# A change to a kernel

A Trainium2 kernel in Tile for eight cores. Each change is traced through the code before it is run; then its result is given, and at the end why.

## The inputs

From the reference program:

~~~python
D_MODEL = 2048
BATCH = 1
SEQ = 512
DEPTH = 2
MIX_WIDTH = D_MODEL
EPS = 1e-6
BLOCK = 128
NEG = -1e30
SWA_WIDTH = MIX_WIDTH // 2
SWA_HEAD_DIM = 64
SWA_Q_HEADS = SWA_WIDTH // SWA_HEAD_DIM
SWA_KV_HEADS = 2
SWA_GROUP = SWA_Q_HEADS // SWA_KV_HEADS
WINDOW = 128
MLA_WIDTH = MIX_WIDTH - SWA_WIDTH
MLA_V_DIM = 128
MLA_HEADS = MLA_WIDTH // MLA_V_DIM
MLA_NOPE_DIM = 128
MLA_ROPE_DIM = 64
MLA_QK_DIM = MLA_NOPE_DIM + MLA_ROPE_DIM
Q_LORA_RANK = 384
KV_LORA_RANK = 256
ROPE_THETA = 10000.0
A_Q = SWA_Q_HEADS * SWA_HEAD_DIM
A_KV = SWA_KV_HEADS * SWA_HEAD_DIM
A_GATE = SWA_WIDTH
B_GATE = MLA_WIDTH
IN_WIDTH = A_Q + 2 * A_KV + A_GATE + Q_LORA_RANK + KV_LORA_RANK + MLA_ROPE_DIM + B_GATE
DEPTH_2 = 1
N_META = 16
SB_HEADS = 8
SB_HEAD_DIM = D_MODEL // 16
SB_WIDTH = SB_HEADS * SB_HEAD_DIM
POOL_WINDOWS = (2, 4, 8, 16)
POOL_GROUPS = len(POOL_WINDOWS)
POOL_WIDTH = D_MODEL // 2
POOL_GROUP_DIM = POOL_WIDTH // POOL_GROUPS
Q_BLOCK = 128
RMS_EPS = 1e-6
def setup_float32(seed=0):
    out = dict(first_inputs(seed))
    for name, value in second_inputs(seed + 1).items():
        if name != "x":
            out[name + "_2"] = value
    return out
def setup_float32(seed=0):
    import zlib
    import numpy as np
    out = dict(_drawn_inputs(seed))
    spreads = {}
    factors = {'attn_norm_g': 6.916,
     'swa_sinks': 3.745,
     'q_a_norm_g': 8.0,
     'kv_a_norm_g': 8.0,
     'meta_tokens_2': 4.388,
     'norm_gain_2': 5.622,
     'final_gain_2': 2.845}
    for name, (base, spread) in spreads.items():
        noise = np.random.default_rng([zlib.crc32(name.encode()), seed]).standard_normal(out[name].shape)
        drawn = base * np.exp(spread * noise) if base else spread * noise
        out[name] = __import__('jax').numpy.asarray(drawn.astype(out[name].dtype))
    for name, factor in factors.items():
        out[name] = (out[name] * factor).astype(out[name].dtype)
    return out
def setup_inputs():
    return {k: jnp.asarray(v).astype(jnp.bfloat16) for k, v in setup_float32(0).items()}
~~~

## The kernel

This version passes the check below. Parts that the changes do not touch are left out, as marked.

~~~python
import numpy as np
import concourse.bass as bass
from concourse import mybir
BF = mybir.dt.bfloat16
F16 = mybir.dt.float16
F32 = mybir.dt.float32
I16 = mybir.dt.int16
AF = mybir.ActivationFunctionType
OP = mybir.AluOpType
AX = mybir.AxisListType
DBG = None
GROUPS = [list(range(8))]
S = 512
NEG = -1e30
XS = 2.0 ** -6
YS = 2.0 ** -6
def input_shard_spec():
    return {}
def _tables():
    p = np.arange(128)
    core = np.zeros((8, 128, 16), np.float32)
    selk = np.zeros((8, 128, 192), np.float16)
# ... lines 23 to 54 left out
    ident = np.eye(128, dtype=np.float32)
# ... lines 56 to 60 left out
def kernel(tc, ins, outs):
    nc = tc.nc
    out = outs[0]
    T = {k: nc.inline_tensor(v, name="tbl_" + k) for k, v in _tables().items()}
    pid = nc.sync.partition_id()
    V, A, PE, G, SY = nc.vector, nc.scalar, nc.tensor, nc.gpsimd, nc.sync
    ds = bass.ds
    grow = (pid * 128) & 768
    def dump(name, ap):
        if DBG is None:
            return
        t = nc.dram_tensor("dbg_" + name, list(ap.shape), ap.dtype)
        nc.sync.dma_start(out=t[:], in_=ap)
        DBG.append("dbg_" + name)
    from contextlib import ExitStack
    es = ExitStack()
    with es:
        cp = es.enter_context(tc.tile_pool(name="const", bufs=1))
        wp = es.enter_context(tc.tile_pool(name="wts", bufs=1))
        bp = es.enter_context(tc.tile_pool(name="big", bufs=3))
        kp = es.enter_context(tc.tile_pool(name="keep", bufs=1))
        wk = es.enter_context(tc.tile_pool(name="work", bufs=2))
        wk8 = es.enter_context(tc.tile_pool(name="work8", bufs=7))
        wk4 = es.enter_context(tc.tile_pool(name="work4", bufs=10))
        sm = es.enter_context(tc.tile_pool(name="small", bufs=4))
        pacc = es.enter_context(tc.tile_pool(name="pacc", bufs=3, space=bass.MemoryType.PSUM))
        psc = es.enter_context(tc.tile_pool(name="psc", bufs=2, space=bass.MemoryType.PSUM))
        ppt = es.enter_context(tc.tile_pool(name="ppt", bufs=2, space=bass.MemoryType.PSUM))
        py = es.enter_context(tc.tile_pool(name="py", bufs=1, space=bass.MemoryType.PSUM))
        def acc_tile():
            return pacc.tile([128, 512], F32, name="acc")
        def sc_tile():
            return psc.tile([128, 512], F32, name="sc")
        def big_tile(shape, dt):
            n = 1
            for d in shape[1:]:
                n *= d
            return bp.tile(shape, dt, name="big")
        x = ins["x"][0]
        pg = nc.gpsimd.partition_id()
        im = cp.tile([128, 256], F32, name="im")
        A.dma_start(out=im[:, 0:128], in_=T["im"][:, 0:128])
        rows0 = cp.tile([26, 128], BF, name="rows0")
        A.dma_start(out=rows0[0:16, :], in_=ins["attn_norm_g"][0].rearrange("(s p) -> s p", p=128))
        A.dma_start(out=rows0[16:22, :], in_=ins["q_a_norm_g"].rearrange("l (s p) -> (l s) p", p=128))
        A.dma_start(out=rows0[22:26, :], in_=ins["kv_a_norm_g"].rearrange("l (s p) -> (l s) p", p=128))
        xn = big_tile([128, 4, 2048], BF)
        xr = x.rearrange("(t p) c -> p t c", p=128)
        def load_x(c):
            SY.dma_start(out=xn[:, :, 512 * c:512 * (c + 1)], in_=xr[:, :, 512 * c:512 * (c + 1)])
        def after(inst, pre):
            if pre is not None:
                tc.add_manual_dep(inst.ins, pre.ins.name,
                                  mybir.DependencyInfo(mybir.DependencyClass.Sync, mybir.DependencyReason.DATA),
                                  reason="hold prefetch")
        def wtile(name, src, ncol, nk=16, pre=None):
            t = wp.tile([128, nk, ncol], BF, name=name)
            after(SY.dma_start(out=t[:], in_=src.rearrange("(k p) c -> p k c", p=128)), pre)
            return t
        w_in = ins["w_in"]
        W = {}
        def load_sh(l, pre=None):
            off = ((pid * 128 + 1280) & 2047) + 1024
            W["sh", l] = wtile("w_sh%d" % l, w_in[l][:, ds(off, 128)], 128, pre=pre)
        def load_qa(l, pre=None):
            W["qa", l] = wtile("w_qa%d" % l, w_in[l][:, ds(pid * 128, 128)], 128, pre=pre)
        def load_b(l, pre=None):
            wq = wp.tile([128, 3, 256], BF, name="w_qb%d" % l)
            src = ins["w_q_b"][l].rearrange("(k p) c -> p k c", p=128)
            after(SY.dma_start(out=wq[:, :, 0:192], in_=src[:, :, ds(pid * 192, 192)]), pre)
            V.tensor_copy(wq[:, :, 192:224], wq[:, :, 160:192])
            V.tensor_copy(wq[:, :, 224:256], wq[:, :, 128:160])
            W["qb", l] = wq
            W["kvb", l] = wtile("w_kvb%d" % l, ins["w_kv_b"][l][:, ds(pid * 256, 256)], 256, 2, pre=pre)
        def load_ga(l, pre=None):
            W["ga", l] = wtile("w_ga%d" % l, w_in[l][:, ds(pid * 128 + 1280, 128)], 128, pre=pre)
        def load_gb(l, pre=None):
            W["gb", l] = wtile("w_gb%d" % l, w_in[l][:, ds(pid * 128 + 3008, 128)], 128, pre=pre)
        def load_out(l, pre=None):
            W["out", l] = wtile("w_out%d" % l, ins["w_out"][l][:, ds(pid * 256, 256)], 256, pre=pre)
# ... lines 141 to 143 left out
        core = cp.tile([128, 16], F32, name="core")
# ... lines 145 to 147 left out
        selk = cp.tile([128, 192], F16, name="selk")
        SY.dma_start(out=selk[:], in_=T["selk"][ds(pid, 1), :, :].rearrange("o p c -> (o p) c"))
        dup = cp.tile([128, 256], F16, name="dup")
        SY.dma_start(out=dup[:], in_=T["dup"][:])
        rows = cp.tile([32, 128], BF, name="rows")
        vrow = cp.tile([1, 520], BF, name="vrow")
        tmpc = kp.tile([128, 2, 512], F32, name="xnew0")
        swat = tmpc[:, 0, :].rearrange("p (a k) -> p a k", a=2)
        rope = cp.tile([128, 3, S], F32, name="rope")
        xo = kp.tile([128, 4, 256], BF, name="xo")
        V.memset(rows[:], 0.0)
        def rows_load(lo, src):
            G.dma_start(out=rows[lo:lo + src.shape[0], :], in_=src)
# ... lines 161 to 163 left out
        G.dma_start(out=vrow[:, 512:516].rearrange("o (l a) -> o l a", l=2), in_=ins["swa_sinks"][:, ds(pg * 2, 2)].unsqueeze(0))
# ... lines 165 to 169 left out
        G.dma_start(out=vrow[:, 0:256], in_=ins["final_norm_g"][ds(pg * 256, 256)].unsqueeze(0))
        G.dma_start(out=vrow[:, 256:512], in_=ins["final_gain_2"][ds(pg * 256, 256)].unsqueeze(0))
        SY.dma_start(out=rope[:], in_=T["rope"][:].rearrange("a p s -> p a s"))
        load_ga(0)
        def loads_consts(pre):
            after(SY.dma_start(out=tmpc[:, 1, 0:256], in_=T["im"][:, 128:384]), pre)
            after(SY.dma_start(out=swat, in_=T["swa"][:]), pre)
            after(SY.dma_start(out=im[:, 128:256], in_=T["im"][:, 384:512]), pre)
            load_gb(0, pre)
        def loads_mid0(pre):
            after(SY.dma_start(out=xo[:], in_=xr[:, :, ds(pid * 256, 256)]), pre)
            load_out(0, pre)
            load_sh(1, pre)
            load_qa(1, pre)
            load_b(1, pre)
            load_ga(1, pre)
            load_gb(1, pre)
            load_out(1, pre)
            load_u(pre)
        w2 = ins["w_in_2"][0]
        B = {}
        def wtile2(name, off, ncol, pre=None):
            return wtile(name, w2[:, ds(off, ncol)], ncol, pre=pre)
        def load_u(pre):
            B["u"] = wtile2("w_u2", grow + 4096, 256, pre)
            w_pw = wp.tile([128, 2, 128], BF, name="w_pw")
            after(SY.dma_start(out=w_pw[:], in_=ins["pool_w_2"][0].rearrange("g r d -> (g r) d")
                               [ds(grow, 256), ds((pid & 1) * 128, 128)].rearrange("(k p) d -> p k d", p=128)), pre)
            B["pw"] = w_pw
        def loads_mid1(pre):
            B["k"] = wtile2("w_qa0", pid * 128 + 1024, 128, pre)
            B["v"] = wtile2("w_ga0", pid * 128 + 2048, 128, pre)
            B["q"] = wtile2("w_sh0", pid * 128, 128, pre)
            B["ga"] = wtile2("w_gb0", pid * 128 + 3072, 128, pre)
            B["gp"] = wtile2("w_sh1", pid * 128 + 5120, 128, pre)
            B["mp"] = wtile2("w_mp2", pid * 256 + 8192, 256, pre)
        def loads_late(pre):
            B["ma"] = wtile2("w_out0", pid * 256 + 6144, 256, pre)
            B["pu"] = wtile("w_ga1", ins["w_pool_up_2"][0][:, ds(pid * 256, 256)], 256, 8, pre)
            B["au"] = wtile("w_qa1", ins["w_attn_up_2"][0][:, ds(pid * 256, 256)], 256, 8, pre)
            B["o"] = wtile("w_out1", ins["w_out_2"][0][:, ds(pid * 256, 256)], 256, pre=pre)
        ident = im[:, 0:128]
        identb = cp.tile([128, 128], BF, name="identb")
        V.tensor_copy(identb[:], im[:, 0:128])
        identh = cp.tile([128, 128], F16, name="identh")
        V.tensor_copy(identh[:], im[:, 0:128])
        onesf = cp.tile([128, 128], F32, name="onesf")
        V.memset(onesf[:], 1.0)
        zerof = cp.tile([128, 1], F32, name="zerof")
        V.memset(zerof[:], 0.0)
        warm = cp.tile([128, 512], BF, name="warm")
        V.memset(warm[:], 0.0)
        onesb = cp.tile([1, 128], BF, name="onesb")
        V.memset(onesb[:], 1.0)
        mhalf = cp.tile([128, 8], F32, name="mhalf")
        G.memset(mhalf[:], -0.5)
        pw_ = psc.tile([128, 512], F32, name="sc")
        for i in range(14):
            PE.matmul(pw_[:], warm[:, 0:128], warm[:], start=True, stop=True)
        cols = cp.tile([128, 26], F32, name="cols")
        cols2 = cp.tile([128, 32], F32, name="cols2")
        pt = psc.tile([128, 26], BF, name="sc")
        PE.transpose(pt[:], rows0[:], identb[0:26, 0:26])
        V.tensor_copy(cols[:], pt[:])
        def order(inst, pre):
            tc.add_manual_dep(inst.ins, pre.ins.name,
                              mybir.DependencyInfo(mybir.DependencyClass.NoSync, mybir.DependencyReason.DATA),
                              reason="queue order")
        gq = {l: cp.tile([128, 1], F32, name="gq%d" % l) for l in range(2)}
        vb = cp.tile([128, 520], F32, name="vb")
        gown1 = cp.tile([128, 2], F32, name="gown1")
        gown2 = cp.tile([128, 2], F32, name="gown2")
        swab = cp.tile([128, 2, 256], F32, name="swab")
        g2col = cp.tile([128, 2, 2], F32, name="g2col")
        maskb = cp.tile([128, 256], BF, name="maskb")
        for l in range(2):
            t = sm.tile([128, 6], F32, name="gtmp")
# ... lines 247 to 250 left out
        def late_consts():
            pt = psc.tile([128, 32], BF, name="sc")
# ... lines 253 to 263 left out
        def late_consts2():
            for a in range(2):
                V.scalar_tensor_tensor(swab[:, a, :], in0=swat[:, 0, :], scalar=core[:, a:a + 1], in1=swat[:, 1, :],
                                       op0=OP.mult, op1=OP.add)
            V.tensor_copy(maskb[:], tmpc[:, 1, 0:256])
        def rsqrt4(dst, src, scale, eps):
            t = sm.tile([128, 4], F32, name="rs_t")
            V.tensor_scalar(t[:], src, scale, eps, op0=OP.mult, op1=OP.add)
            G.tensor_tensor(dst, t[:], mhalf[:, 0:4], op=OP.pow)
        def bcast4(name, rs4, mul=1.0, pre=None):
            dg = wk8.tile([128, 4, 128], F32, name="w2")
            for t in range(4):
                i_ = V.tensor_scalar(dg[:, t, :], ident, rs4[:, t:t + 1], mul, op0=OP.mult, op1=OP.mult)
                if t == 0 and pre is not None:
                    order(i_, pre)
            pb = sc_tile()
            PE.matmul(pb[:], onesf[:], dg[:].rearrange("p t j -> p (t j)"), start=True, stop=True)
            bc = kp.tile([128, 512], F32, name=name)
            A.copy(bc[:], pb[:])
            return bc
        def tok_sums(dst, sqs, pre=None, rhs=None):
            rhs = rhs or [onesf[:, 0:1]] * len(sqs)
            w = rhs[0].shape[1]
            ps_ = psc.tile([128, 4 * w], F32, name="sc")
            n = len(sqs)
            for t in range(4):
                for i, sq in enumerate(sqs):
                    mm = PE.matmul(ps_[:, t * w:(t + 1) * w], sq[:, t * 128:(t + 1) * 128], rhs[i], start=(i == 0), stop=(i == n - 1))
                    if pre is not None:
                        order(mm, pre)
                        pre = None
            V.tensor_copy(dst, ps_[:])
            return mm
        def keep_warm(n, pre):
            ps_ = psc.tile([128, 512], F32, name="sc")
            for i in range(n):
                mm = PE.matmul(ps_[:], identb[:], warm[:], start=True, stop=True)
                if i == 0 and pre is not None:
                    order(mm, pre)
        def scaled(w, hi, lo, loeng, pre=None):
            for c in range(4):
                k = slice(4 * c, 4 * c + 4)
                g = cols[:, k].unsqueeze(2).to_broadcast([128, 4, 128])
                if lo is None:
                    i_ = G.tensor_tensor(hi[:, k, :], w[:, k, :], g, op=OP.mult)
                    if c == 0:
                        order(i_, pre)
                    continue
                t = wk8.tile([128, 4, 128], F32, name="w2")
                G.tensor_tensor(t[:], w[:, k, :], g, op=OP.mult)
                i_ = A.copy(hi[:, k, :], t[:])
                loeng.tensor_tensor(lo[:, k, :], t[:], hi[:, k, :], op=OP.subtract)
                yield i_
        wsc = [wp.tile([128, 16, 256], F16, name=n) for n in ("w_out1", "w_u2", "w_mp2")]
# ... lines 318 to 321 left out
        for s in range(16):
            tp = pacc.tile([128, 512], BF, name="acc")
# ... lines 324 to 326 left out
        ss0 = kp.tile([128, 4, 4], F32, name="ss0")
        rse0 = kp.tile([128, 4], F32, name="rse0")
        sqi = []
        for c in range(4):
            for t in range(4):
                junk = wk4.tile([128, 512], BF, name="w1")
# ... lines 333 to 342 left out
        def x_stats():
            ssum0 = sm.tile([128, 4], F32, name="ssum0")
            V.reduce_sum(ssum0[:], ss0[:], axis=AX.X)
            rsqrt4(rse0[:], ssum0[:], 1.0 / 2048, 1e-6)
            return bcast4("bc", rse0)
        xres = kp.tile([128, 2, 512], F32, name="xres0")
        def own_x():
            for m in range(2):
                tp = psc.tile([128, 512], BF, name="sc")
                for t in range(4):
                    PE.transpose(tp[:, t * 128:(t + 1) * 128], xo[:, t, m * 128:(m + 1) * 128], identb[:])
                A.copy(xres[:, m, :], tp[:])
        def mm_unit(acc, pairs, first=True, last=True):
            n = len(pairs)
            for i, (w, r) in enumerate(pairs):
                mm = PE.matmul(acc, w, r, start=(first and i == 0), stop=(last and i == n - 1))
            return mm
        def split_unit(acc, pairs, n0, mid):
            mm = mm_unit(acc, pairs[:n0], True, False)
            r = mid(mm)
            mm_unit(acc, pairs[n0:], False, True)
            return r
        def gate_in(acc, bc):
            h = wk8.tile([128, 512], F32, name="w2")
            V.tensor_mul(h[:], acc[:], bc[:])
            return h
        def gate_out(h, name):
            t = wk8.tile([128, 512], F32, name="w2")
            A.activation(t[:], h[:], AF.Tanh, scale=0.5)
            g = kp.tile([128, 512], F32, name=name)
            V.scalar_tensor_tensor(g[:], in0=t[:], scalar=1.0, in1=h[:], op0=OP.add, op1=OP.mult)
            return g
        def gate(acc, bc, name):
            return gate_out(gate_in(acc, bc), name)
        def transpose_p(P_, nblk, src_w=128):
            pt = ppt.tile([128, nblk, 128], F16, name="pt")
            for i in range(nblk):
                PE.transpose(pt[:, i, :], P_[i], identh[:])
            o = wk4.tile([128, 4, 128], F16, name="w1")
            V.tensor_copy(o[:, 0:nblk, :], pt[:])
            return o
        def layer(l, units, rse, make_bc, dual, xres, gown, last):
# ... lines 385 to 387 left out
            mine = kp.tile([128, nh], F16, name="mine_c")
# ... lines 389 to 392 left out
            sq = wk8.tile([128, 512], F32, name="w2")
            A.activation(sq[:], acc[:], AF.Square)
            msum = kp.tile([128, 4], F32, name="msum")
# ... lines 396 to 399 left out
            esum = kp.tile([128, 8, 4], F32, name="esum")
            with tc.collective(replica_groups=GROUPS, shared_outs=[ec[:], esum[:]], sems=np_ + 1) as cc:
# ... lines 402 to 404 left out
                for a in range(np_):
                    cc.wait_inc(cc.sems[a], inc[a], acquire=[ec[:, a, :, :]])
                cc.wait_inc(cc.sems[np_], i2, acquire=[esum[:]])
            if l == 0:
                loads_consts(lastmm)
            bc = make_bc()
            qdt = F32 if dual else F16
            qa = kp.tile([128, 512], qdt, name="qa")
            V.scalar_tensor_tensor(qa[:], in0=acc[:], scalar=0.125, in1=bc[:], op0=OP.mult, op1=OP.mult)
            def slot(s, part):
                return ec[:, part, s, :]
# ... lines 416 to 419 left out
            for j in range(2):
                r = wk8.tile([128, 512], F32, name="w2")
# ... lines 422 to 427 left out
            rw = kp.tile([128, 2, 4], F32, name="rw")
            for j, w_ in enumerate((384, 256)):
                V.scalar_tensor_tensor(rw[:, j, :], in0=rse[:], scalar=1.0 / w_, in1=rse[:], op0=OP.mult, op1=OP.mult)
            lat = kp.tile([128, 2, 4], F32, name="lat")
# ... lines 432 to 436 left out
            lat_end = G.tensor_tensor(lat[:], lat[:], rse[:].unsqueeze(1).to_broadcast([128, 2, 4]), op=OP.mult)
            rkv = lat[:, 1, :]
            qs = kp.tile([128, 4], F32, name="qs")
            G.tensor_scalar(qs[:], lat[:, 0, :], 192.0 ** -0.5, None, op0=OP.mult)
            nqs = kp.tile([128, 4], F32, name="nqs")
            lat_end = G.tensor_scalar(nqs[:], lat[:, 0, :], -(192.0 ** -0.5), None, op0=OP.mult)
            if l == 0:
                list(scaled(W["ga", 0][:], H0["ga"], None, None, lat_end))
                list(scaled(W["gb", 0][:], H0["gb"], None, None, lat_end))
            acc = acc_tile()
            first = PE.matmul(acc[:], selk[:, 0:128], slot(6, 0), start=True, stop=not dual)
# ... lines 448 to 453 left out
            ka = kp.tile([128, 512], qdt, name="ka")
            V.tensor_mul(ka[:], acc[:], bc[:])
            pv = psc.tile([128, 4, 64], F32, name="sc")
            for t in range(4):
                PE.matmul(pv[:, t, :], slot(7, 0)[:, t * 128:(t + 1) * 128], selk[:, 128:192], start=True, stop=True)
            va = kp.tile([128, 4, 64], F16, name="va")
# ... lines 460 to 462 left out
            ysw = kp.tile([128, 512], F16, name="ysw")
            sink = vb[:, 512 + 2 * l:514 + 2 * l]
            swa_p = []
            for n in range(4):
                k0 = 0 if n else 128
                sc = wk8.tile([128, 2, 257], F32, name="w2")
                V.tensor_copy(sc[:, :, 256:257], sink.unsqueeze(2))
                mx = sm.tile([128, 2], F32, name="mx")
                for a in range(2):
                    pscr = psc.tile([128, 256], F32, name="sc")
# ... lines 473 to 476 left out
                nm = sm.tile([128, 2], F32, name="nm")
                V.tensor_scalar(nm[:], mx[:], -1.0, None, op0=OP.mult)
                P_ = wk4.tile([128, 2, 264], F16, name="w1")
                su = sm.tile([128, 2], F32, name="su")
# ... lines 481 to 486 left out
            qn = kp.tile([128, 512], qdt, name="qn")
# ... lines 488 to 490 left out
            qr = kp.tile([128, 512], qdt, name="qr")
# ... lines 492 to 494 left out
            k1c = wk8.tile([128, 512], F32, name="w2")
# ... lines 496 to 498 left out
            kr = kp.tile([128, 512], qdt, name="kr")
            k2c = wk8.tile([128, 512], F32, name="w2")
            k2i = V.tensor_mul(k2c[:], k2[:], rb[1][:])
            G.tensor_tensor(kr[:], k1c[:], k2c[:], op=OP.add)
            bkv = bcast4("bkv", rkv, 1.0, k2i)
            acc = acc_tile()
            mm_unit(acc[:], [(wkv[:, k, 0:128], slot(3 + k, a)) for a in parts for k in range(2)])
            kn = kp.tile([128, 512], qdt, name="kn")
            V.tensor_mul(kn[:], acc[:], bkv[:])
            pv = sc_tile()
            vm = kp.tile([128, 4, 128], F16, name="vm")
# ... lines 510 to 516 left out
            ypa = py.tile([128, 512], F32, name="yps")
            for n, k0, P_, su in swa_p:
                rc = sm.tile([128, 2], F32, name="rc")
# ... lines 520 to 529 left out
            yml = kp.tile([128, 512], F16, name="yml")
            mla_p = []
            for i in range(4):
# ... lines 533 to 538 left out
                mx = sm.tile([128, 1], F32, name="mmx")
                V.reduce_max(mx[:], pscr[:, 0:w_], axis=AX.X)
                V.tensor_mul(mx[:], mx[:], nqs[:, i:i + 1])
                P_ = wk4.tile([128, 512], F16, name="w1")
                su = sm.tile([128, 1], F32, name="msu")
                A.activation(P_[:, 0:w_], pscr[:, 0:w_], AF.Exp, bias=mx[:], scale=qs[:, i:i + 1], accum_out=su[:])
                mla_p.append((i, w_, q_, P_, su))
            if l == 0:
                acc = acc_tile()
                mm_unit(acc[:], units("ga", False))
                ga = gate(acc, bc, "gga")
            if l == 1:
                ga = gate_out(gah, "gga")
            V.scalar_tensor_tensor(ysw[:], in0=ypa[:], scalar=YS, in1=ga[:], op0=OP.mult, op1=OP.mult)
            yps = py.tile([128, 512], F32, name="yps")
            for i, w_, q_, P_, su in mla_p:
                rc = sm.tile([128, 1], F32, name="mrc")
# ... lines 556 to 558 left out
                for kb in range(i + 1):
                    PE.matmul(yps[:, q_], vm[:, kb, :], pt[:, kb, :], start=(kb == 0), stop=(kb == i))
            acc = acc_tile()
            mm_unit(acc[:], units("gb", False))
            gb = gate(acc, bc, "ggb")
            V.scalar_tensor_tensor(yml[:], in0=yps[:], scalar=YS, in1=gb[:], op0=OP.mult, op1=OP.mult)
            if l == 0:
                own_x()
            else:
                meta_mm()
            ey = big_tile([128, 2, 8, 512], F16)
            with tc.collective(replica_groups=GROUPS, shared_outs=[ey[:]], sems=2) as cc:
                i0 = cc.remote_dma_broadcast_einops(ey[:, 0, :, :], ysw[:], remote_sem=cc.sems[0], repeat="R p f -> S p R f")
                i1 = cc.remote_dma_broadcast_einops(ey[:, 1, :, :], yml[:], remote_sem=cc.sems[1], repeat="R p f -> S p R f")
                cc.wait_inc(cc.sems[0], i0, acquire=[ey[:, 0, :, :]])
                cc.wait_inc(cc.sems[1], i1, acquire=[ey[:, 1, :, :]])
            wo = W["out", l]
            xnew = kp.tile([128, 2, 512], F32, name="xnew%d" % l)
            ns = 8 if last else 4
            mx_ = [kp.tile([128, 528], F16, name="mx%d" % m)[:, 0:512] for m in range(2)]
            msum = kp.tile([128, ns], F32, name="msum2")
            accs = [acc_tile(), acc_tile()]
            for h in range(2):
                for m in range(2):
                    lastmm = mm_unit(accs[m][:], [(wo[:, 8 * h + s, 128 * m:128 * m + 128], ey[:, h, s, :]) for s in range(8)],
                            first=(h == 0), last=(h == 1))
            sqs = []
            for m in range(2):
                V.scalar_tensor_tensor(xnew[:, m, :], in0=accs[m][:], scalar=0.5 / YS, in1=xres[:, m, :], op0=OP.mult, op1=OP.add)
                A.activation(mx_[m], xnew[:, m, :], AF.Copy, scale=gown[:, m:m + 1])
                sq = wk8.tile([128, 512], F32, name="w2")
                A.activation(sq[:], xnew[:, m, :], AF.Square)
                sqs.append(sq[:])
            keep_warm(14, lastmm)
            tok_sums(msum[:], sqs, None, [g2col[:, m, :] for m in range(2)] if last else None)
            ex = big_tile([128, 2, 8, 512], F16)
            e2 = kp.tile([128, 8, ns], F32, name="e2")
            with tc.collective(replica_groups=GROUPS, shared_outs=[ex[:], e2[:]], sems=3) as cc:
                inc = [cc.remote_dma_broadcast_einops(ex[:, m, :, :], mx_[m], remote_sem=cc.sems[m], repeat="R p f -> S p R f")
                       for m in range(2)]
                i2 = cc.remote_dma_broadcast_einops(e2[:], msum[:], remote_sem=cc.sems[2], repeat="R p f -> S p R f")
                for m in range(2):
                    cc.wait_inc(cc.sems[m], inc[m], acquire=[ex[:, m, :, :]])
                cc.wait_inc(cc.sems[2], i2, acquire=[e2[:]])
            hi2 = [(2 * s + m, ex[:, m, s, :]) for m in range(2) for s in range(8)]
            return xnew, hi2, e2
        def gathered_sum(e2, j=0, n=1):
            t = sm.tile([128, 4], F32, name="gsum")
            V.reduce_sum(t[:], e2[:].rearrange("p s (t j) -> p j t s", j=n)[:, j], axis=AX.X)
            return t
        def units0(name, use_lo):
            p_ = [(H0[name][:, k, :], xT[:, k, :]) for k in range(16)]
            if use_lo:
                p_ += [(L0[name][:, k, :], xT[:, k, :]) for k in range(16)]
            return p_
        hmt = kp.tile([128, 16, 16], F16, name="hmt")
        def meta():
            mtt = kp.tile([128, 4, 256], BF, name="xo")
            mt, hm = mtt[:, 0, :], mtt[:, 1, :].bitcast(F16)
            SY.dma_start(out=mt, in_=ins["meta_tokens_2"].rearrange("t (c f) -> (t c) f", c=8))
            mst = kp.tile([128, 2], F32, name="mst")
            junk = wk4.tile([128, 512], BF, name="w1")
            V.tensor_tensor_reduce(junk[:, 0:256], mt, mt, 1.0, 0.0, OP.mult, OP.add, mst[:, 0:1])
            pm = psc.tile([128, 1], F32, name="sc")
            PE.matmul(pm[:], im[:, 128:256], mst[:, 0:1], start=True, stop=True)
            V.tensor_scalar(mst[:, 1:2], pm[:], 1.0 / 2048, 1e-6, op0=OP.mult, op1=OP.add)
            G.tensor_tensor(mst[:, 1:2], mst[:, 1:2], mhalf[:, 0:1], op=OP.pow)
            V.tensor_scalar(hm, mt, mst[:, 1:2], None, op0=OP.mult)
            pm = psc.tile([128, 2, 128], F16, name="sc")
            for h in range(2):
                PE.transpose(pm[:, h, :], hm[:, h * 128:(h + 1) * 128], identh[:])
            for h in range(2):
                V.tensor_mul(hmt.rearrange("p (c h) t -> p h c t", h=2)[:, h],
                             pm[:, h, :].rearrange("p (t c) -> p c t", c=8),
                             cols2[:, 0:16].rearrange("p (c h) -> p h c", h=2)[:, h].unsqueeze(2).to_broadcast([128, 8, 16]))
        kmeta = kp.tile([128, 16], F16, name="kmeta")
        umeta = kp.tile([128, 16], F32, name="umeta")
        vmeta = kp.tile([16, 128], F16, name="vmeta")
        def combine():
            wc = B["u"][:].bitcast(F16)[:, :, 0:128]
            B["wc"] = wc
            for c in range(4):
                uT = wk8.tile([128, 2, 512], BF, name="w2")
                for j in range(2):
                    pt = ppt.tile([128, 4, 128], BF, name="pt")
# ... lines 644 to 650 left out
        def meta_mm():
            wc = B["wc"]
            pmm = psc.tile([128, 2, 16], F32, name="sc")
            for j, w_ in enumerate((B["k"][:], wc)):
                mm_unit(pmm[:, j, :], [(w_[:, s, :], hmt[:, s, :]) for s in range(16)])
            V.tensor_copy(kmeta[:], pmm[:, 0, :])
            V.tensor_copy(umeta[:], pmm[:, 1, :])
            pvm = psc.tile([16, 128], F32, name="sc")
            mm_unit(pvm[:], [(hmt[:, s, :], B["v"][:, s, :]) for s in range(16)])
            V.tensor_copy(vmeta[:], pvm[:])
        x1, hi1, e1 = layer(0, units0, rse0, x_stats, True, xres, gown1, False)
        dump("x1", x1[:])
        rse1 = kp.tile([128, 4], F32, name="rse1")
        def bc_1():
            rsqrt4(rse1[:], gathered_sum(e1)[:], 1.0 / 2048, 1e-6)
            V.tensor_scalar(rse1[:], rse1[:], 1.0 / XS, None, op0=OP.mult)
            return bcast4("bc", rse1)
        def units1(name, use_lo):
            return [(W[name, 1][:, k, :], r) for k, r in hi1]
        x2, hi2, e1 = layer(1, units1, rse1, bc_1, False, x1, gown2, True)
        dump("x2", x2[:])
        hsr = kp.tile([128, 4, 256], F32, name="xnew0")
        for t in range(4):
            pt = psc.tile([128, 256], F32, name="sc")
            for m in range(2):
                PE.transpose(pt[:, m * 128:(m + 1) * 128], x2[:, m, t * 128:(t + 1) * 128], ident)
            V.tensor_mul(hsr[:, t, :], pt[:], vb[:, 0:256])
        r1 = kp.tile([128, 4], F32, name="r1")
        rsqrt4(r1[:], gathered_sum(e1, 0, 2)[:], 1.0 / 2048, 1e-6)
        g2s = gathered_sum(e1, 1, 2)
        rt = sm.tile([128, 4], F32, name="rt")
        V.tensor_mul(rt[:], g2s[:], r1[:])
        V.tensor_mul(rt[:], rt[:], r1[:])
        r2 = kp.tile([128, 4], F32, name="r2")
        rsqrt4(r2[:], rt[:], 1.0 / 2048, 1e-6)
        r12 = kp.tile([128, 4], F32, name="r12")
        V.tensor_mul(r12[:], r1[:], r2[:])
        bc2 = bcast4("bc", r12, 1.0 / XS)
        def gate2(acc, bc, name):
            h = wk8.tile([128, 512], F32, name="w2")
            V.tensor_mul(h[:], acc[:], bc[:])
            t = wk8.tile([128, 512], F32, name="w2")
            A.activation(t[:], h[:], AF.Sigmoid)
            g = kp.tile([128, 512], F32, name=name)
            V.tensor_mul(g[:], t[:], h[:])
            return g
        kT = kp.tile([128, 528], F16, name="mx1")
        V.tensor_copy(kT[:, 0:16], kmeta[:])
        mixed = kp.tile([128, 528], F32, name="mine_c")
        V.tensor_copy(mixed[:, 0:16], umeta[:])
        wc = B["wc"]
        def unit2(w_, hook=None):
            acc = acc_tile()
            lastmm = mm_unit(acc[:], [(w_[:, k, :], r) for k, r in hi2])
            if hook:
                hook(lastmm)
            return acc
        qT = kp.tile([128, 512], F16, name="ysw")
        acc = unit2(B["q"][:], loads_late)
        V.scalar_tensor_tensor(qT[:], in0=acc[:], scalar=128.0 ** -0.5, in1=bc2[:], op0=OP.mult, op1=OP.mult)
        acc = unit2(B["k"][:])
        V.tensor_mul(kT[:, 16:528], acc[:], bc2[:])
        vT = kp.tile([128, 512], F16, name="yml")
        acc = unit2(B["v"][:])
        V.tensor_mul(vT[:], acc[:], bc2[:])
        pt = ppt.tile([128, 4, 128], F16, name="pt")
        for t in range(4):
            PE.transpose(pt[:, t, :], vT[:, t * 128:(t + 1) * 128], identh[:])
        v2 = kp.tile([128, 4, 128], F16, name="vm")
        A.copy(v2[:], pt[:])
        Ps = []
        for i in range(4):
# ... lines 723 to 725 left out
            zm = ppt.tile([128, 16], F32, name="pt")
# ... lines 727 to 729 left out
            om = kp.tile([128, 528], F32, name=("qn", "qr", "kr", "kn")[i])
# ... lines 731 to 733 left out
            P_ = wk8.tile([128, 532], F32, name="w2")
# ... lines 735 to 738 left out
        oT = py.tile([128, 512], F32, name="yps")
        for i in range(4):
            w_ = 128 * (i + 1) + 16
            q_ = slice(i * 128, (i + 1) * 128)
            a_ = wk4.tile([128, 528], F16, name="w1")
            V.tensor_sub(a_[:, 0:w_], Ps[i][:, 1:w_ + 1], Ps[i][:, 0:w_])
            ptm = ppt.tile([16, 128], F16, name="pt")
            PE.transpose(ptm[:], a_[:, 0:16], identh[:])
            am = wk.tile([16, 128], F16, name="sb_am")
# ... lines 748 to 752 left out
        acc = unit2(wc)
        V.tensor_mul(mixed[:, 16:528], acc[:], bc2[:])
        s1 = wk8.tile([128, 532], F32, name="w2")
        V.tensor_add(s1[:, 1:528], mixed[:, 1:528], mixed[:, 0:527])
        s2 = wk8.tile([128, 532], F32, name="w2")
        V.scalar_tensor_tensor(s2[:, 3:528], in0=s1[:, 1:526], scalar=core[:, 8:9], in1=s1[:, 3:528], op0=OP.mult, op1=OP.add)
        s3 = wk8.tile([128, 532], F32, name="w2")
        V.scalar_tensor_tensor(s3[:, 7:528], in0=s2[:, 3:524], scalar=core[:, 9:10], in1=s2[:, 7:528], op0=OP.mult, op1=OP.add)
        s4 = wk8.tile([128, 532], F32, name="w2")
        V.scalar_tensor_tensor(s4[:, 16:528], in0=s3[:, 8:520], scalar=core[:, 10:11], in1=s3[:, 16:528], op0=OP.mult, op1=OP.add)
        pl = wk8.tile([128, 512], F32, name="w2")
        V.scalar_tensor_tensor(pl[:], in0=s4[:, 16:528], scalar=core[:, 11:12], in1=mixed[:, 16:528], op0=OP.mult, op1=OP.subtract)
        acc = unit2(B["gp"][:])
        gp = gate2(acc, bc2, "gga")
        psc5 = kp.tile([128, 1], F32, name="psc5")
        V.tensor_scalar(psc5[:], cols2[:, 22:23], YS, None, op0=OP.mult)
        opl = kp.tile([128, 512], F16, name="opl")
        V.scalar_tensor_tensor(opl[:], in0=pl[:], scalar=psc5[:], in1=gp[:], op0=OP.mult, op1=OP.mult)
        acc = unit2(B["ga"][:])
        ga2 = gate2(acc, bc2, "ggb")
        oat = kp.tile([128, 512], F16, name="xo")
        V.scalar_tensor_tensor(oat[:], in0=oT[:], scalar=YS, in1=ga2[:], op0=OP.mult, op1=OP.mult)
        eo = big_tile([128, 2, 8, 512], F16)
        with tc.collective(replica_groups=GROUPS, shared_outs=[eo[:]], sems=2) as cc:
            i0 = cc.remote_dma_broadcast_einops(eo[:, 0, :, :], opl[:], remote_sem=cc.sems[0], repeat="R p f -> S p R f")
            i1 = cc.remote_dma_broadcast_einops(eo[:, 1, :, :], oat[:], remote_sem=cc.sems[1], repeat="R p f -> S p R f")
            cc.wait_inc(cc.sems[0], i0, acquire=[eo[:, 0, :, :]])
            cc.wait_inc(cc.sems[1], i1, acquire=[eo[:, 1, :, :]])
        for t in range(4):
            G.tensor_scalar(hsr[:, t, :], hsr[:, t, :], r1[:, t:t + 1], None, op0=OP.mult)
        em = []
        for p_, (t0, t1) in enumerate(((0, 384), (384, 512))):
            n = t1 - t0
            sg = {}
            for nm_ in ("mp", "ma"):
                for m in range(2):
                    acc = acc_tile()
                    mm_unit(acc[:, 0:n], [(B[nm_][:, k, 128 * m:128 * m + 128], r[:, t0:t1]) for k, r in hi2])
                    g = kp.tile([128, 512], F32, name={"mp0": "ka", "mp1": "qa", "ma0": "qn", "ma1": "kn"}["%s%d" % (nm_, m)])
# ... lines 792 to 794 left out
            mg = wk8.tile([128, 2, n], F16, name="w2")
            tps = []
            for m in range(2):
                acc = acc_tile()
                mm_unit(acc[:, 0:n], [(B["pu"][:, s, 128 * m:128 * m + 128], eo[:, 0, s, t0:t1]) for s in range(8)])
                t = wk8.tile([128, 512], F32, name="w2")
                V.tensor_mul(t[:, 0:n], acc[:, 0:n], sg["mp", m][:, 0:n])
                tps.append(t)
            for m in range(2):
                acc = acc_tile()
                mm_unit(acc[:, 0:n], [(B["au"][:, s, 128 * m:128 * m + 128], eo[:, 1, s, t0:t1]) for s in range(8)])
                t = wk8.tile([128, 512], F32, name="w2")
# ... lines 807 to 809 left out
            with tc.collective(replica_groups=GROUPS, shared_outs=[e[:]], sems=1) as cc:
                inc = cc.remote_dma_broadcast_einops(e[:].rearrange("p s m n -> p s (m n)"), mg[:].rearrange("p m n -> p (m n)"),
                                                     remote_sem=cc.sems[0], repeat="R p f -> S p R f")
                cc.wait_inc(cc.sems[0], inc, acquire=[e[:]])
            em.append(e)
        fin = [wk4.tile([128, 258], I16, name="w1") for t in range(4)]
        eft = big_tile([128, 4, 8, 258], I16)
        fo = big_tile([128, 4, 8, 256], BF)
        def final_part(t):
            e, o_ = (em[0], t * 128) if t < 3 else (em[1], 0)
            acc = pacc.tile([128, 256], F32, name="acc")
            mm_unit(acc[:], [(e[:, s, m, o_:o_ + 128], B["o"][:, 2 * s + m, :]) for m in range(2) for s in range(8)])
            hs = wk8.tile([128, 256], F32, name="w2")
            V.scalar_tensor_tensor(hs[:], in0=acc[:], scalar=1.0 / YS, in1=hsr[:, t, :], op0=OP.mult, op1=OP.add)
            junk = wk8.tile([128, 256], F32, name="w2")
            A.activation(junk[:], hs[:], AF.Square, accum_out=fin[t][:, 256:258].bitcast(F32))
            V.scalar_tensor_tensor(fin[t][:, 0:256].bitcast(F16), in0=hs[:], scalar=XS, in1=vb[:, 256:512], op0=OP.mult, op1=OP.mult)
        def final_out(t):
            ef = eft[:, t, :, :]
            fs = sm.tile([128, 1], F32, name="fs")
            V.reduce_sum(fs[:], ef[:, :, 256:258].bitcast(F32).rearrange("p r o -> p o r"), axis=AX.X)
            V.tensor_scalar(fs[:], fs[:], XS * XS / 2048, 1e-6 * XS * XS, op0=OP.mult, op1=OP.add)
            fr = sm.tile([128, 1], F32, name="fr")
            G.tensor_tensor(fr[:], fs[:], mhalf[:, 0:1], op=OP.pow)
            V.tensor_scalar(fo[:, t, 0:6, :], ef[:, 0:6, 0:256].bitcast(F16), fr[:], None, op0=OP.mult)
            A.activation(fo[:, t, 6:8, :], ef[:, 6:8, 0:256].bitcast(F16), AF.Copy, scale=fr[:])
            SY.dma_start(out=out[0, t * 128:(t + 1) * 128, :], in_=fo[:, t, :, :].rearrange("p r c -> p (r c)"))
        def send(cc, t):
            return cc.remote_dma_broadcast_einops(eft[:, t, :, :], fin[t][:], remote_sem=cc.sems[t], repeat="R p f -> S p R f")
        with tc.collective(replica_groups=GROUPS, shared_outs=[eft[:]], sems=4) as cc:
            inc = []
            for t in range(3):
                final_part(t)
                inc.append(send(cc, t))
            cc.wait_inc(cc.sems[0], inc[0], acquire=[eft[:, 0, :, :]])
            final_out(0)
            final_part(3)
            inc.append(send(cc, 3))
            for t in range(1, 4):
                cc.wait_inc(cc.sems[t], inc[t], acquire=[eft[:, t, :, :]])
        for t in range(1, 4):
            final_out(t)
~~~

## The check

Each version is built for the chip and then run in the instruction-level simulator with its race detector on. The run must end, and the outputs must be finite and agree with the reference within bounds. A version can fail by a data race, a semaphore race, a deadlock, NaN or inf, wrong values, a read of memory that it has not written, or a refusal by the build. The simulator fills memory that was never written with NaN and refuses most reads of bytes that still belong to an earlier tile. Tile gives a tile its slot at its first write; tiles of one tag take their slots in the order in which the code first writes them, while other ready work may be reordered; a deadlock over slots is found when the kernel is built.

## Change 1, to the kernel above

~~~diff
--- before.py
+++ after.py
@@ -294,8 +294,7 @@
                         pre = None
             V.tensor_copy(dst, ps_[:])
             return mm
-        def keep_warm(n, pre):
-            ps_ = psc.tile([128, 512], F32, name="sc")
+        def warm_mm(ps_, n, pre=None):
             for i in range(n):
                 mm = PE.matmul(ps_[:], identb[:], warm[:], start=True, stop=True)
                 if i == 0 and pre is not None:
@@ -366,11 +365,15 @@
             h = wk8.tile([128, 512], F32, name="w2")
             V.tensor_mul(h[:], acc[:], bc[:])
             return h
-        def gate_out(h, name):
+        def gate_out(h, name, on_pool=False):
             t = wk8.tile([128, 512], F32, name="w2")
             A.activation(t[:], h[:], AF.Tanh, scale=0.5)
             g = kp.tile([128, 512], F32, name=name)
-            V.scalar_tensor_tensor(g[:], in0=t[:], scalar=1.0, in1=h[:], op0=OP.add, op1=OP.mult)
+            if on_pool:
+                G.tensor_tensor(t[:], t[:], h[:], op=OP.mult)
+                G.tensor_tensor(g[:], t[:], h[:], op=OP.add)
+            else:
+                V.scalar_tensor_tensor(g[:], in0=t[:], scalar=1.0, in1=h[:], op0=OP.add, op1=OP.mult)
             return g
         def gate(acc, bc, name):
             return gate_out(gate_in(acc, bc), name)
@@ -439,6 +442,8 @@
             qs = kp.tile([128, 4], F32, name="qs")
             G.tensor_scalar(qs[:], lat[:, 0, :], 192.0 ** -0.5, None, op0=OP.mult)
             nqs = kp.tile([128, 4], F32, name="nqs")
+            dgk = wk8.tile([128, 4, 128], F32, name="w2")
+            G.tensor_tensor(dgk[:], ident.unsqueeze(1).to_broadcast([128, 4, 128]), rkv.unsqueeze(2).to_broadcast([128, 4, 128]), op=OP.mult)
             lat_end = G.tensor_scalar(nqs[:], lat[:, 0, :], -(192.0 ** -0.5), None, op0=OP.mult)
             if l == 0:
                 list(scaled(W["ga", 0][:], H0["ga"], None, None, lat_end))
@@ -466,7 +471,7 @@
             for n in range(4):
                 k0 = 0 if n else 128
                 sc = wk8.tile([128, 2, 257], F32, name="w2")
-                V.tensor_copy(sc[:, :, 256:257], sink.unsqueeze(2))
+                G.tensor_copy(sc[:, :, 256:257], sink.unsqueeze(2))
                 mx = sm.tile([128, 2], F32, name="mx")
                 for a in range(2):
                     pscr = psc.tile([128, 256], F32, name="sc")
@@ -500,7 +505,10 @@
             k2c = wk8.tile([128, 512], F32, name="w2")
             k2i = V.tensor_mul(k2c[:], k2[:], rb[1][:])
             G.tensor_tensor(kr[:], k1c[:], k2c[:], op=OP.add)
-            bkv = bcast4("bkv", rkv, 1.0, k2i)
+            pb = sc_tile()
+            PE.matmul(pb[:], onesf[:], dgk[:].rearrange("p t j -> p (t j)"), start=True, stop=True)
+            bkv = kp.tile([128, 512], F32, name="bkv")
+            A.copy(bkv[:], pb[:])
             acc = acc_tile()
             mm_unit(acc[:], [(wkv[:, k, 0:128], slot(3 + k, a)) for a in parts for k in range(2)])
             kn = kp.tile([128, 512], qdt, name="kn")
@@ -548,7 +556,7 @@
                 mm_unit(acc[:], units("ga", False))
                 ga = gate(acc, bc, "gga")
             if l == 1:
-                ga = gate_out(gah, "gga")
+                ga = gate_out(gah, "gga", True)
             V.scalar_tensor_tensor(ysw[:], in0=ypa[:], scalar=YS, in1=ga[:], op0=OP.mult, op1=OP.mult)
             yps = py.tile([128, 512], F32, name="yps")
             for i, w_, q_, P_, su in mla_p:
@@ -561,35 +569,49 @@
             acc = acc_tile()
             mm_unit(acc[:], units("gb", False))
             gb = gate(acc, bc, "ggb")
-            V.scalar_tensor_tensor(yml[:], in0=yps[:], scalar=YS, in1=gb[:], op0=OP.mult, op1=OP.mult)
+            for c0 in (0, 256):
+                V.scalar_tensor_tensor(yml[:, c0:c0 + 256], in0=yps[:, c0:c0 + 256], scalar=YS, in1=gb[:, c0:c0 + 256],
+                                       op0=OP.mult, op1=OP.mult)
             if l == 0:
                 own_x()
             else:
                 meta_mm()
-            ey = big_tile([128, 2, 8, 512], F16)
-            with tc.collective(replica_groups=GROUPS, shared_outs=[ey[:]], sems=2) as cc:
-                i0 = cc.remote_dma_broadcast_einops(ey[:, 0, :, :], ysw[:], remote_sem=cc.sems[0], repeat="R p f -> S p R f")
-                i1 = cc.remote_dma_broadcast_einops(ey[:, 1, :, :], yml[:], remote_sem=cc.sems[1], repeat="R p f -> S p R f")
-                cc.wait_inc(cc.sems[0], i0, acquire=[ey[:, 0, :, :]])
-                cc.wait_inc(cc.sems[1], i1, acquire=[ey[:, 1, :, :]])
+            eyt = big_tile([128, 8192], F16)
+            cuts = ((0, ysw[:], 512), (4096, yml[:, 0:256], 256), (6144, yml[:, 256:512], 256))
+            ey = [eyt[:, o:o + 8 * n].rearrange("p (s n) -> p s n", s=8) for o, _, n in cuts]
+            with tc.collective(replica_groups=GROUPS, shared_outs=[eyt[:]], sems=3) as cc:
+                inc = [cc.remote_dma_broadcast_einops(ey[h], y, remote_sem=cc.sems[h], repeat="R p f -> S p R f")
+                       for h, (_, y, _) in enumerate(cuts)]
+                for h in range(3):
+                    cc.wait_inc(cc.sems[h], inc[h], acquire=[ey[h]])
             wo = W["out", l]
             xnew = kp.tile([128, 2, 512], F32, name="xnew%d" % l)
+            if last:
+                hsr = hold["hsr"] = kp.tile([128, 4, 256], F32, name="hsr")
             ns = 8 if last else 4
             mx_ = [kp.tile([128, 528], F16, name="mx%d" % m)[:, 0:512] for m in range(2)]
             msum = kp.tile([128, ns], F32, name="msum2")
             accs = [acc_tile(), acc_tile()]
-            for h in range(2):
+            for h, c0, c1 in ((0, 0, 512), (1, 0, 256), (2, 256, 512)):
                 for m in range(2):
-                    lastmm = mm_unit(accs[m][:], [(wo[:, 8 * h + s, 128 * m:128 * m + 128], ey[:, h, s, :]) for s in range(8)],
-                            first=(h == 0), last=(h == 1))
+                    lastmm = mm_unit(accs[m][:, c0:c1], [(wo[:, 8 * min(h, 1) + s, 128 * m:128 * m + 128], ey[h][:, s, :]) for s in range(8)],
+                                     first=(h == 0), last=(h > 0))
             sqs = []
+            wt = ppt.tile([128, 512], F32, name="pt")
+            warm_mm(wt, 7, lastmm)
             for m in range(2):
                 V.scalar_tensor_tensor(xnew[:, m, :], in0=accs[m][:], scalar=0.5 / YS, in1=xres[:, m, :], op0=OP.mult, op1=OP.add)
                 A.activation(mx_[m], xnew[:, m, :], AF.Copy, scale=gown[:, m:m + 1])
                 sq = wk8.tile([128, 512], F32, name="w2")
                 A.activation(sq[:], xnew[:, m, :], AF.Square)
                 sqs.append(sq[:])
-            keep_warm(14, lastmm)
+                if last:
+                    pt = psc.tile([128, 4, 128], F32, name="sc")
+                    for t in range(4):
+                        PE.transpose(pt[:, t, :], xnew[:, m, t * 128:(t + 1) * 128], ident)
+                    V.tensor_mul(hsr[:, :, 128 * m:128 * m + 128], pt[:],
+                                 vb[:, 128 * m:128 * m + 128].unsqueeze(1).to_broadcast([128, 4, 128]))
+                warm_mm(wt, 4)
             tok_sums(msum[:], sqs, None, [g2col[:, m, :] for m in range(2)] if last else None)
             ex = big_tile([128, 2, 8, 512], F16)
             e2 = kp.tile([128, 8, ns], F32, name="e2")
@@ -611,6 +633,7 @@
             if use_lo:
                 p_ += [(L0[name][:, k, :], xT[:, k, :]) for k in range(16)]
             return p_
+        hold = {}
         hmt = kp.tile([128, 16, 16], F16, name="hmt")
         def meta():
             mtt = kp.tile([128, 4, 256], BF, name="xo")
@@ -669,22 +692,15 @@
             return [(W[name, 1][:, k, :], r) for k, r in hi1]
         x2, hi2, e1 = layer(1, units1, rse1, bc_1, False, x1, gown2, True)
         dump("x2", x2[:])
-        hsr = kp.tile([128, 4, 256], F32, name="xnew0")
-        for t in range(4):
-            pt = psc.tile([128, 256], F32, name="sc")
-            for m in range(2):
-                PE.transpose(pt[:, m * 128:(m + 1) * 128], x2[:, m, t * 128:(t + 1) * 128], ident)
-            V.tensor_mul(hsr[:, t, :], pt[:], vb[:, 0:256])
+        t1 = sm.tile([128, 4], F32, name="t1")
+        V.tensor_scalar(t1[:], gathered_sum(e1, 0, 2)[:], 1.0 / 2048, 1e-6, op0=OP.mult, op1=OP.add)
+        t2 = sm.tile([128, 4], F32, name="t2")
+        V.tensor_scalar(t2[:], gathered_sum(e1, 1, 2)[:], 1.0 / 2048, None, op0=OP.mult)
+        V.scalar_tensor_tensor(t2[:], in0=t1[:], scalar=1e-6, in1=t2[:], op0=OP.mult, op1=OP.add)
+        r12 = kp.tile([128, 4], F32, name="r12")
+        G.tensor_tensor(r12[:], t2[:], mhalf[:, 0:4], op=OP.pow)
         r1 = kp.tile([128, 4], F32, name="r1")
-        rsqrt4(r1[:], gathered_sum(e1, 0, 2)[:], 1.0 / 2048, 1e-6)
-        g2s = gathered_sum(e1, 1, 2)
-        rt = sm.tile([128, 4], F32, name="rt")
-        V.tensor_mul(rt[:], g2s[:], r1[:])
-        V.tensor_mul(rt[:], rt[:], r1[:])
-        r2 = kp.tile([128, 4], F32, name="r2")
-        rsqrt4(r2[:], rt[:], 1.0 / 2048, 1e-6)
-        r12 = kp.tile([128, 4], F32, name="r12")
-        V.tensor_mul(r12[:], r1[:], r2[:])
+        G.tensor_tensor(r1[:], t1[:], mhalf[:, 0:4], op=OP.pow)
         bc2 = bcast4("bc", r12, 1.0 / XS)
         def gate2(acc, bc, name):
             h = wk8.tile([128, 512], F32, name="w2")
@@ -779,7 +795,7 @@
             cc.wait_inc(cc.sems[0], i0, acquire=[eo[:, 0, :, :]])
             cc.wait_inc(cc.sems[1], i1, acquire=[eo[:, 1, :, :]])
         for t in range(4):
-            G.tensor_scalar(hsr[:, t, :], hsr[:, t, :], r1[:, t:t + 1], None, op0=OP.mult)
+            G.tensor_scalar(hold["hsr"][:, t, :], hold["hsr"][:, t, :], r1[:, t:t + 1], None, op0=OP.mult)
         em = []
         for p_, (t0, t1) in enumerate(((0, 384), (384, 512))):
             n = t1 - t0
@@ -815,12 +831,14 @@
         fin = [wk4.tile([128, 258], I16, name="w1") for t in range(4)]
         eft = big_tile([128, 4, 8, 258], I16)
         fo = big_tile([128, 4, 8, 256], BF)
-        def final_part(t):
+        def final_part(t, pre=None):
             e, o_ = (em[0], t * 128) if t < 3 else (em[1], 0)
             acc = pacc.tile([128, 256], F32, name="acc")
             mm_unit(acc[:], [(e[:, s, m, o_:o_ + 128], B["o"][:, 2 * s + m, :]) for m in range(2) for s in range(8)])
             hs = wk8.tile([128, 256], F32, name="w2")
-            V.scalar_tensor_tensor(hs[:], in0=acc[:], scalar=1.0 / YS, in1=hsr[:, t, :], op0=OP.mult, op1=OP.add)
+            i_ = V.scalar_tensor_tensor(hs[:], in0=acc[:], scalar=1.0 / YS, in1=hold["hsr"][:, t, :], op0=OP.mult, op1=OP.add)
+            if pre is not None:
+                order(i_, pre)
             junk = wk8.tile([128, 256], F32, name="w2")
             A.activation(junk[:], hs[:], AF.Square, accum_out=fin[t][:, 256:258].bitcast(F32))
             V.scalar_tensor_tensor(fin[t][:, 0:256].bitcast(F16), in0=hs[:], scalar=XS, in1=vb[:, 256:512], op0=OP.mult, op1=OP.mult)
@@ -831,9 +849,10 @@
             V.tensor_scalar(fs[:], fs[:], XS * XS / 2048, 1e-6 * XS * XS, op0=OP.mult, op1=OP.add)
             fr = sm.tile([128, 1], F32, name="fr")
             G.tensor_tensor(fr[:], fs[:], mhalf[:, 0:1], op=OP.pow)
-            V.tensor_scalar(fo[:, t, 0:6, :], ef[:, 0:6, 0:256].bitcast(F16), fr[:], None, op0=OP.mult)
+            i_ = V.tensor_scalar(fo[:, t, 0:6, :], ef[:, 0:6, 0:256].bitcast(F16), fr[:], None, op0=OP.mult)
             A.activation(fo[:, t, 6:8, :], ef[:, 6:8, 0:256].bitcast(F16), AF.Copy, scale=fr[:])
             SY.dma_start(out=out[0, t * 128:(t + 1) * 128, :], in_=fo[:, t, :, :].rearrange("p r c -> p (r c)"))
+            return i_
         def send(cc, t):
             return cc.remote_dma_broadcast_einops(eft[:, t, :, :], fin[t][:], remote_sem=cc.sems[t], repeat="R p f -> S p R f")
         with tc.collective(replica_groups=GROUPS, shared_outs=[eft[:]], sems=4) as cc:
@@ -842,8 +861,7 @@
                 final_part(t)
                 inc.append(send(cc, t))
             cc.wait_inc(cc.sems[0], inc[0], acquire=[eft[:, 0, :, :]])
-            final_out(0)
-            final_part(3)
+            final_part(3, final_out(0))
             inc.append(send(cc, 3))
             for t in range(1, 4):
                 cc.wait_inc(cc.sems[t], inc[t], acquire=[eft[:, t, :, :]])
~~~

### Trace

1. The hunks in order.
 - `keep_warm` becomes `warm_mm(ps_, n, pre)`, with the PSUM tile passed in.
 - `gate_out` gains a Pool form: two `G.tensor_tensor` on `t`, `h`, `g`.
 - `dgk`, a new "w2" tile of `wk8` (7 slots), is written by Pool before `lat_end`.
 - The sink column copy moves from V to G.
 - `bkv` is built from `dgk`, with no `bcast4`.
 - Layer 1 calls `gate_out(gah, "gga", True)`.
 - `yml` is written in two halves; `ey` becomes `eyt` [128, 8192] with three views and three semaphores.
 - New tile "hsr" in `kp`, 4 KiB per partition; the output matmuls run on column ranges; `wt` in `ppt` tag "pt"; transposes move into the layer.
 - `hold`, then `r1`/`r12` algebra; `final_part` gets an order edge.

2. `warm_mm` callers. The removed name `keep_warm` has its one printed call replaced. `wt` is [128, 512] F32, 2 KiB, one bank. PSUM banks are 3 + 2 + 2 + 1 = 8, and tags "acc", "sc", "pt", "yps" are unchanged, so the count stays 8. `wt` is never read; each matmul has `start=True`, so it only overwrites. Matmuls into one bank come from one engine and one full row tile, in order.

3. Pool gate. The old value is (t+1)·h; the new is t·h + h, equal. `t`, `h`, `g` are all SBUF: `gah` comes either from `gate_in` (a "w2" tile) or from left-out lines. Is `gah` PSUM? The old `gate_out` was given `gah` as `h[:]`, and A may read PSUM, but `gate_in` exists to make the SBUF product; the line that assigns `gah` is left out. In-place `t` on Pool is elementwise, same partition. `gate_out` allocates one "w2" as before.

4. `dgk`. `ident` is `im[:, 0:128]`, F32 SBUF, broadcast along a stride-zero dim to [128,4,128]; `rkv = lat[:, 1, :]` is [128,4] broadcast along the last. `dgk[p,t,j] = ident[p,j]·rkv[p,t]`, the same diagonal as `bcast4` with mul 1.0. `rkv` is complete: the `G.tensor_tensor(lat...)` precedes it, and Tile orders the RAW. `onesf` matmul of [128,512] F32 fills one bank; then `A.copy` to "bkv".

5. Does `dgk` deadlock "w2"? It is first written before `lat_end`, and released after the matmul near `bkv`. Between these, "w2" tiles written are: in layer 0 `scaled` with `lo=None`, none, because `continue` comes before `t`; then the printed `sc` tiles, four of [128,2,257], then `k1c`, `k2c`, plus left-out ones. With 7 slots, `dgk` holds one throughout. The four `sc` tiles: the sum columns are read by the Exp into `P_`, so each `sc` is released once its activation is done, without anything later than itself; `swa_p` keeps `P_` and `su`, which are "w1" and small. So `sc` tiles recycle. `k1c` and `k2c` are released by `kr`. In layer 1 `gah` is held too, from somewhere left out to after the MLA loop. Held long: `dgk`, `gah`, then `k1c`, `k2c`: four of seven, leaving three for rotation. Left-out lines 416–427, 448–453 and 481–498 could hold others: `rb[1]` is used with `k2`, and lines 420–427 make `r` in "w2" twice, `for j in range(2)`. If `rb` is these `r` tiles, they are held too: `dgk`, `gah`, r0, r1, k1c, k2c are six of seven. Old `bcast4` took `dg` as one "w2" at the end, with `gah`, r0, r1 (released after `k2i`), k1c, k2c. So the tightest moment is six plus one temporary, still within seven if no further is held.

6. Could slot rotation order matter? A slot is taken at first write, in code order, from whichever is free. `dgk` precedes the `sc` tiles; each `sc` waits for any release. The waits are on releases that follow from earlier code. A cycle would need a tile whose release waits on a later "w2". `dgk`'s release waits on the PE matmul, which waits on `pb` ("sc" PSUM, two slots), first written behind the attention work's "sc" tiles. That attention work needs "w2" slots for `sc`, of which at least one is available by the count above. It closes on the printed lines.

7. Sink copy on G. `vb` and `sc` are SBUF tiles; out [128,2,1], in [128,2,1]. Its writer now is Pool, while left-out V lines write `sc[:, :, 0:256]`, and the bytes are disjoint. First write order of `sc` is in code order; a Pool first write takes the slot. In layer 0 the Pool queue before it carries `scaled` work only.

8. Halves of `yml`. c0 = 0 and 256 cover 0..511. `cuts` offsets: 0 + 8·512 = 4096; 4096 + 8·256 = 6144; 6144 + 2048 = 8192. `eyt` is 16 KiB, as the old [2,8,512]. Views [128, 8, n] are contiguous. Broadcast source `yml[:, 0:256]` is [128,256] and the destination `ey[1]` [128,8,256] matches "S p R f". Three sems, three waits, one per send; `shared_outs=[eyt[:]]` covers all three. The final collectives use four sems with one increment each, so the count per collective is not new.

9. Output matmuls. For h=0, columns 0:512 have `first=True`, so s=0 has start and the whole bank's bits are cleared; `last=False`. h=1: columns 0:256, `first=False`, adds; last stops. h=2: 256:512, `first=False`, adds where the h=0 writes set the bits. No second start clears the bank. Weights: `8*min(h,1)+s` gives 0..7, 8..15, 8..15. Stop has no effect on hardware by the Trainium skill's PSUM page. Does a stop on 0:256 upset the remaining half? On hardware the bits persist, so h=2 adds. The two banks `accs[0]`, `accs[1]` are separate tiles.

10. PSUM slots in the tail. `wt` is a third "pt" user after the transposes; `transpose_p` tiles are released by `V.tensor_copy`. `wt` holds one of two until its last warm matmul (m=1). `pt` in the `last` branch takes "sc", two slots, each released by the V multiply. `tok_sums` takes "sc" after. The warm matmuls between depend on nothing but `wt`. No waits return.

11. Transposes of `xnew`: F32 [128,128] in, `ident` F32, `pt` F32 2 KiB, one bank. `hsr[:, t, 128m:+128]` = transpose · `vb[:, 128m:+128]` broadcast over t: the same as the old `vb[:, 0:256]` over m. One PSUM input, legal. `hold` is defined at `hold = {}`, in the enclosing scope, before `layer` is called; the local `hsr` assignment does not shadow anything read elsewhere in `layer`. All later reads use `hold["hsr"]`.

12. Space for "hsr". The old one used tag "xnew0", [128,4,256] F32, 4 KiB, shared with `tmpc`/`xnew0`; the new tag adds 4096 bytes. The removed `r2` [128,4] (16 bytes) goes; `rt` leaves `sm`, `t1`, `t2` come: 4 slots each. Total is not formable from printed lines, since several tiles are left out; partial sums: `bp` 3×16 KiB = 48, "w2" 7 × 2128 bytes ≈ 14.5 KiB, "w1" 10 × 1056 ≈ 10.3 KiB, wts: `w_sh` 2×4, `w_qa` 2×4, `w_ga` 2×4, `w_gb` 2×4, `w_out` 2×8, `w_u2` 8, `w_mp2` 8, qb 3, kvb 2, pw 0.5: 69.5 KiB. `const` is about 15 KiB and `keep` about 45 KiB. The sum, near 203 KiB of about 208, is not safely closed, as left-out lines could hide tiles.

13. That sum to the byte, for `keep`: xnew0 4096, xo 2048, xres0 4096, xnew1 4096, bc 2048, bkv 2048, gga 2048, ggb 2048, qa 2048, ka 2048, qn, qr, kr, kn 2112 each = 8448, ysw 1024, yml 1024, va 512, vm 1024, mx0/mx1 2112, mine_c at least 2112, hmt 512, opl 1024, esum 128, e2 256, small ones about 640: about 45.4 KB, 44.4 KiB. `const`: im 1024, selk 384, dup 512, rope 6144, rows0 and rows 512, vrow 1040, vb 2080, swab 2048, maskb 512, identb 256, identh 256, onesf 512, warm 1024, onesb 256, others about 400: 16.6 KiB. With 48 + 14.5 + 10.3 + 69.5 + 44.4 + 16.6 = 203.3 KiB, small tags are added at perhaps 1–3 KiB with padding. It fits on printed lines, narrowly.

14. r12 algebra. Old: r1² = 1/t1, where t1 = g1/2048 + 1e-6; r2 = (g2·r1²/2048 + 1e-6)^-½; r12 = r1·r2 = (t1·(g2/(2048·t1) + 1e-6))^-½ = (g2/2048 + 1e-6·t1)^-½. New: t2 = t1·1e-6 + g2/2048, power -½. Equal. The "gsum" tag has four slots, each consumed at once.

15. Final order edge: `order(i_, pre)` is NoSync from `final_out(0)`'s V op to `final_part(3)`'s V op, both V, and in code order already. No cycle: `final_out(0)` needs the `cc.sems[0]` traffic from earlier sends and a "big" slot for `fo`, which the earlier `final_part` calls free, and remote cores reach it likewise.

16. Weighing: every traced hunk keeps the values and the ordering. The riskiest new access is the column-split accumulation into `accs[m]`, where `first=(h == 0)` leaves one clear per bank. Next is the space for "hsr" and the long-held `dgk`, neither fully visible. The forecast is a pass, with a build refusal over space or slots as the main residue.

Verdict before the run: it passes the check (chance of passing: 73 in 100).

### Result

The version was refused by the build.

~~~text
ValueError: Not enough space for pool "work4" with 10.3125 kb per partition, max_allocated=0 in MemoryType.SB. There was 9.5625 kb per partition left
Pool allocated at kernel.py:84
~~~

## Why change 1 failed

Another version passed the same check. Against the failing version:

~~~diff
--- before.py
+++ after.py
@@ -587,7 +587,7 @@
             wo = W["out", l]
             xnew = kp.tile([128, 2, 512], F32, name="xnew%d" % l)
             if last:
-                hsr = hold["hsr"] = kp.tile([128, 4, 256], F32, name="hsr")
+                hsr = hold["hsr"] = kp.tile([128, 4, 256], F32, name="xres0")
             ns = 8 if last else 4
             mx_ = [kp.tile([128, 528], F16, name="mx%d" % m)[:, 0:512] for m in range(2)]
             msum = kp.tile([128, ns], F32, name="msum2")
@@ -595,7 +595,7 @@
             for h, c0, c1 in ((0, 0, 512), (1, 0, 256), (2, 256, 512)):
                 for m in range(2):
                     lastmm = mm_unit(accs[m][:, c0:c1], [(wo[:, 8 * min(h, 1) + s, 128 * m:128 * m + 128], ey[h][:, s, :]) for s in range(8)],
-                                     first=(h == 0), last=(h > 0))
+                                     first=(h == 0), last=(h == 2))
             sqs = []
             wt = ppt.tile([128, 512], F32, name="pt")
             warm_mm(wt, 7, lastmm)
~~~

The message decides the rule: a pool's bytes must fit in what remains of each partition. "work4" asks for 10 slots of 1056 bytes (10.3125 KiB, from `[128, 528]` F16) and finds 9.5625 KiB, 768 bytes too few.

The cause is `hsr = hold["hsr"] = kp.tile([128, 4, 256], F32, name="hsr")`: a new tag in the `bufs=1` pool, 4096 bytes. The old tile shared tag "xnew0". Elsewhere the change adds 128 bytes (`t1`, `t2` for `rt`, four slots, each padded to 32 bytes) and saves 32 (`r2`), so it grows by 4192. Adding every printed tag, with each slot padded to 32 bytes, gives 215520 bytes against about 208 KiB, the SBUF page's usable size: about 2,700 over. The earlier kernel had about 1,500 to spare. "work4" is only the pool that found no room.

The repair's `name="xres0"` removes the tag and cures the fault, leaving about 1,400 bytes by the same sum. That tile is also 4096 bytes, and its last printed read is layer 0's `in1=xres[:, m, :]`. "xnew0" would have made `hsr` wait, because inside layer 1 it is `x1`, still read for `m = 1` after `hsr` is written for `m = 0` in the code.

On a chip. The build refuses this version, so no program exists and nothing reaches a chip.

The trace in hindsight. Step 13 went wrong. It claims the `keep` sum "to the byte", yet its list (xnew0, xo, xres0, xnew1 and so on) omits `hsr`, the one tile step 12 had just counted as 4096 new bytes. It then says "It fits on printed lines, narrowly". Adding 4 KiB to its 203.3 gives 207.3, and its own "1–3 KiB" of small tags passes 208.

It also takes `bp` as 48 KiB, though `eft` is `[128, 4, 8, 258]` I16, 16512 bytes, so three slots take 48.375 KiB. Step 12's "Total is not formable" was too cautious: the printed tags suffice for the sum, and they come to more than 208 KiB. Its own sum, "near 203 KiB", was also short: with each slot padded to 32 bytes `keep` with `hsr` is 48.5 KiB and not "about 45", `const` is 16.7 KiB and not "about 15", and the whole is 210.5 KiB.

Step 7 is false where it says that in layer 0 the Pool queue before the sink copy "carries `scaled` work only": the `pow` of `rsqrt4` and the writes of `lat`, `qs`, `nqs` and `dgk` are Pool work before it too. That has no part in the refusal.

Step 16 names space as a residue but still forecasts a pass. The readings of `r12` and the three column ranges were not reached by this run. The repair also changes the stop flag; the message does not connect it with the refusal.

To carry over. When a change gives a tile a new tag in a `bufs=1` pool near the limit, add every printed tag in bytes with the new one in the list, taking the largest tile of each tag, padded to 32 bytes and times its `bufs`, and compare with the usable bytes per partition.
